# A change to a kernel

A Trainium2 kernel in Tile. Each change is traced through the code before it is run; then its result is given, and at the end why.

## The inputs

From the reference program:

~~~python
D_MODEL = 1024
BATCH = 1
SEQ = 1024
DEPTH = 1
GRID_W = 64
CTX_LEN = 256
HEAD_DIM = 64
W_SC = D_MODEL // 4
W_NA = D_MODEL // 2
NA_HEADS = W_NA // HEAD_DIM
W_CF = D_MODEL // 4
D_MIX = W_SC + W_NA + W_CF
SC_K = 3
CF_K = 31
NA_ROWS = 8
NA_COLS = 16
NORM_EPS = 1e-6
LN_EPS = 1e-5
PROJ_SIZES = [W_SC] * 4 + [W_NA] * 4 + [W_CF] * 3
PROJ_SPLITS = [int(s) for s in np.cumsum(PROJ_SIZES)[:-1]]
D_PROJ = int(sum(PROJ_SIZES))
kernel_name = "hybrid_conv_natten_conformer_dit"
_first_inputs = setup_inputs
_narrow_inputs = setup_inputs
_drawn_inputs = setup_inputs
def setup_inputs(seed: int = 0) -> dict:
    key = jax.random.key(seed)
    ks = jax.random.split(key, 16)
    f32 = jnp.float32
    nrm = lambda k, shape, s: (jax.random.normal(k, shape, f32) * s).astype(f32)
    return {
        "x": nrm(ks[0], (BATCH, SEQ, D_MODEL), 1.0),
        "c": nrm(ks[1], (BATCH, D_MODEL), 1.0),
        "ctx": nrm(ks[2], (BATCH, CTX_LEN, D_MODEL), 1.0),
        "c_ctx": nrm(ks[3], (D_MODEL,), 1.0),
        "norm_g": 1.0 + nrm(ks[4], (DEPTH, D_MODEL), 0.02),
        "w_ada": nrm(ks[5], (DEPTH, D_MODEL, 3 * D_MODEL), 0.5 * D_MODEL ** -0.5),
        "b_ada": nrm(ks[6], (DEPTH, 3 * D_MODEL), 0.02),
        "w_in": nrm(ks[7], (DEPTH, D_MODEL, D_PROJ), D_MODEL ** -0.5),
        "conv_sc": nrm(ks[8], (DEPTH, SC_K, W_SC), SC_K ** -0.5),
        "rpb": nrm(ks[9], (DEPTH, NA_HEADS, 2 * NA_ROWS - 1, 2 * NA_COLS - 1), 0.1),
        "conv_cf": nrm(ks[10], (DEPTH, CF_K, W_CF), CF_K ** -0.5),
        "conv_cf_b": nrm(ks[11], (DEPTH, W_CF), 0.02),
        "ln_cf_g": 1.0 + nrm(ks[12], (DEPTH, W_CF), 0.02),
        "ln_cf_b": nrm(ks[13], (DEPTH, W_CF), 0.02),
        "w_out": nrm(ks[14], (DEPTH, D_MIX, D_MODEL), D_MIX ** -0.5),
        "final_g": 1.0 + nrm(ks[15], (D_MODEL,), 0.02),
    }
def setup_inputs(seed=0):
    import zlib
    import numpy as np
    out = dict(_first_inputs(seed))
    spreads = {}
    factors = {'ctx': 14.622,
     'norm_g': 8.0,
     'b_ada': 4.896,
     'rpb': 200.0,
     'conv_cf_b': 200.0,
     'ln_cf_g': 200.0,
     'ln_cf_b': 200.0,
     'final_g': 24.03,
     'c_ctx': 3.816,
     'conv_cf': 5.678}
    for name, (base, spread) in spreads.items():
        noise = np.random.default_rng([zlib.crc32(name.encode()), seed]).standard_normal(out[name].shape)
        drawn = base * np.exp(spread * noise) if base else spread * noise
        out[name] = __import__('jax').numpy.asarray(drawn.astype(out[name].dtype))
    for name, factor in factors.items():
        out[name] = (out[name] * factor).astype(out[name].dtype)
    return out
def setup_inputs(seed=0):
    out = dict(_narrow_inputs(seed))
    wider = {'rpb': 12.0, 'ln_cf_g': 12.0, 'ln_cf_b': 10.6, 'final_g': 3.26}
    for name, times in wider.items():
        mean = out[name].mean()
        out[name] = (mean + times * (out[name] - mean)).astype(out[name].dtype)
    return out
def setup_inputs(seed=0):
    import zlib
    import numpy as np
    out = dict(_drawn_inputs(seed))
    spreads = {}
    factors = {'ctx': 8.0, 'c_ctx': 8.0}
    for name, (base, spread) in spreads.items():
        noise = np.random.default_rng([zlib.crc32(name.encode()), seed]).standard_normal(out[name].shape)
        drawn = base * np.exp(spread * noise) if base else spread * noise
        out[name] = __import__('jax').numpy.asarray(drawn.astype(out[name].dtype))
    for name, factor in factors.items():
        out[name] = (out[name] * factor).astype(out[name].dtype)
    return out
~~~

## The kernel

This version passes the check below. Parts that the changes do not touch are left out, as marked.

~~~python
from contextlib import ExitStack
import concourse.bass as bass
import concourse.tile as tile
from concourse import mybir
from concourse.masks import make_identity
F32 = mybir.dt.float32
F32R = mybir.dt.float32r
AF = mybir.ActivationFunctionType
ALU = mybir.AluOpType
AX = mybir.AxisListType
PSUM = bass.MemoryType.PSUM
DRAM = bass.MemoryType.DRAM
P = 128
D = 1024
KT = D // P
T = 1024
TC = 256
TA = T + TC
HALF = 512
# ... lines 20 to 22 left out
NTAP = 31
# ... lines 24 to 28 left out
COL0 = (0, 8, 24, 32)
CTYPE = (0, 1, 1, 2)
W = 32
KROWS = 12
WIN = KROWS * W
NKEY = WIN + TC
UROWS = 31
R_CF, R_CFB, R_LNG, R_LNB, R_SC = 0, 62, 64, 66, 68
def f32(ap):
    return ap.bitcast(F32)
class Builder:
    def __init__(self, tc, a, out, es):
        self.tc, self.nc, self.a, self.out, self.es = tc, tc.nc, a, out, es
        self.now, self.coros = 0.0, []
    def pool(self, name, bufs=1, space=None, side=None):
# ... lines 44 to 46 left out
        if side is not None:
            kw["side"] = side
        if space is not DRAM:
            kw["reuse_waits"] = "tile"
# ... lines 51 to 56 stand in the diff
        try:
            gap = next(c[2])
            c[0] = self.now + gap
        except StopIteration:
# ... lines 61 to 72 left out
    def run(self, *gens):
        for g in gens:
            for _ in g:
                self.poll()
    def split(self, hi, lo, src, eng=None):
        nc = self.nc
        nc.scalar.activation(out=hi, in_=src, func=AF.Copy)
        (eng or nc.vector).tensor_tensor(out=lo, in0=src, in1=f32(hi), op=ALU.subtract)
    def column_rows(self, parts):
        rows = self.sp_b.tile([P, P], F32, name="rows", bufs=2)
        r = 0
        for src, k in parts:
            self.nc.sync.dma_start(out=rows[r:r + k], in_=src)
            r += k
        return rows, r
    def columns(self, name, rows):
        nc = self.nc
        rows, n = rows
        ps = self.ps_s.tile([P, 2 * HALF], F32, name="ps_s", tag="s")
        nc.tensor.transpose(out=ps[:, 0:n], in_=rows[0:n, :], identity=self.ident[0:n, 0:n])
        cols = self.cp.tile([P, n], F32, name=name)
        nc.vector.tensor_copy(out=cols, in_=ps[:, 0:n])
        return cols
    def c_parts(self):
        a = self.a
        return [(a["c"].rearrange("o (k p) -> (o k) p", p=P), 8), (a["c_ctx"].rearrange("(k p) -> k p", p=P), 8)]
    def constants(self, crows):
        nc = self.nc
        cp = self.cp
        self.ident = ident = cp.tile([P, P], F32, name="ident")
        make_identity(nc, ident)
        self.mhalf = cp.tile([P, 16], F32, name="mhalf")
        nc.gpsimd.memset(self.mhalf, -0.5)
        cv = self.columns("cvec", crows)
        th = cp.tile([P, 16], F32, name="th")
        nc.scalar.activation(out=th, in_=cv, func=AF.Tanh, scale=0.5)
        nc.vector.scalar_tensor_tensor(out=th, in0=th, scalar=1.0, in1=cv, op0=ALU.add, op1=ALU.mult)
        self.stat = stat = cp.tile([P, KT, 2, 2], F32R, name="stat")
        thv = th.rearrange("p (s k) -> p k s", s=2)
# ... lines 112 to 121 stand in the diff
        nc, a = self.nc, self.a
        self.cols = cols = self.columns("convc", self.column_rows([
            (a["conv_cf"].rearrange("o t (h p) -> (o t h) p", p=P), 62),
            (a["conv_cf_b"].rearrange("o (h p) -> (o h) p", p=P), 2),
# ... lines 126 to 128 left out
        self.half_w = self.cp.tile([P, 62], F32, name="half_w")
        nc.vector.tensor_scalar(out=self.half_w, in0=cols[:, R_CF:R_CF + 62], scalar1=0.5, scalar2=None,
                                op0=ALU.mult)
        self.half_ln = self.cp.tile([P, 4], F32, name="half_ln")
        nc.vector.tensor_scalar(out=self.half_ln, in0=cols[:, R_LNG:R_LNG + 4], scalar1=0.5, scalar2=None,
                                op0=ALU.mult)
    def ada_load(self, k):
        wa = self.sp_w.tile([P, KT, 2, P], F32, name="wa", bufs=3)
        for s in range(2):
            src = self.a["w_ada"][:, s * D + k * P:s * D + (k + 1) * P].rearrange("(k p) n -> p k n", p=P)
            self.nc.sync.dma_start(out=wa[:, :, s, :], in_=src)
        return wa
    def ada_mm(self, k, wa):
        nc = self.nc
        hk = KT // 2
        w = wa.rearrange("p k s n -> p k (s n)")
        pa = self.ps_s.tile([P, 2 * HALF], F32, name="ps_s", tag="s")
        ps = pa[0:4, 0:2 * P]
# ... lines 147 to 153 stand in the diff
                nc.tensor.matmul(ps, lhsT=st, rhs=wh[:, i], start=(kk == 0), stop=False)
                nc.tensor.matmul(ps, lhsT=st, rhs=wl[:, i], start=False, stop=(kk == KT - 1))
        row = self.sp_s.tile([4, 2 * P], F32, name="ada_row")
        nc.scalar.activation(out=row, in_=ps, func=AF.Copy)
        return pa, row
    def ada_cols(self, k, pa, row):
        nc = self.nc
        pt = pa[:, HALF:HALF + 8]
        for s in range(2):
            nc.tensor.transpose(out=pt[:, 4 * s:4 * s + 4], in_=row[:, s * P:(s + 1) * P],
                                identity=self.ident[0:4, 0:4])
        t = self.sp_s.tile([P, 2, 2], F32, name="ada_t")
        nc.vector.tensor_reduce(out=t, in_=pt.rearrange("p (s c h) -> p s c h", s=2, c=2), axis=AX.X, op=ALU.add)
        nc.vector.tensor_scalar(out=self.shift[:, k, :], in0=t[:, 0, :], scalar1=self.mod[:, 8 + k:9 + k],
                                scalar2=None, op0=ALU.add)
        nc.vector.tensor_scalar(out=self.scl[:, k, :], in0=t[:, 1, :], scalar1=self.mod[:, 16 + k:17 + k],
                                scalar2=self.mod[:, k:k + 1], op0=ALU.add, op1=ALU.mult)
    def hsel(self, part, k, t0, n):
        if t0 < T:
            return self.h_lat[part][:, k, t0:t0 + n]
        return self.h_ctx[part][:, k, t0 - T:t0 - T + n]
    def hh(self, k, t0, n):
# ... lines 176 to 185 left out
    def norm_group(self, xs):
        nc = self.nc
        n = len(xs)
        ss = self.sp_s.tile([P, n], F32, name="ss", bufs=4)
        for i, x in enumerate(xs):
            sq = self.sp_s.tile([P, D], F32, name="sq", bufs=1)
            nc.scalar.activation(out=sq, in_=x, func=AF.Square, accum_out=ss[:, i:i + 1])
        self.rstd(ss, ss, 1.0 / D, EPS)
        for i, x in enumerate(xs):
            nc.vector.tensor_scalar(out=x, in0=x, scalar1=ss[:, i:i + 1], scalar2=None, op0=ALU.mult)
# ... lines 196 to 200 left out
    def h_block(self, groups):
        nc = self.nc
        pt = self.ps_t.tile([P, 2 * HALF], F32, name="ps_t", tag="pt")
        for g, (k, xs, t0, src, eng) in enumerate(groups):
            for i, x in enumerate(xs):
                nc.tensor.transpose(out=pt[:, g * HALF + i * P:g * HALF + (i + 1) * P], in_=x[:, k * P:(k + 1) * P],
                                    identity=self.ident)
        for g, (k, xs, t0, src, eng) in enumerate(groups):
            n = len(xs) * P
            ps = pt[:, g * HALF:g * HALF + n]
            scl, shift = self.scl[:, k, src:src + 1], self.shift[:, k, src:src + 1]
            raw = self.sp_h.tile([P, HALF], F32, name="h_raw")[:, 0:n]
            if eng is nc.scalar:
                nc.scalar.activation(out=raw, in_=ps, func=AF.Identity, scale=scl, bias=shift)
            else:
                nc.vector.tensor_scalar(out=raw, in0=ps, scalar1=scl, scalar2=shift, op0=ALU.mult, op1=ALU.add)
            self.split(self.hh(k, t0, n), self.hl(k, t0, n), raw)
    def load_w(self, src, eng=None):
        parts = []
        hk = KT // 2
        for g in range(2):
            wr = self.wp.tile([P, hk, P], F32, name="wr", bufs=2)
            self.nc.sync.dma_start(out=wr, in_=src[g * hk * P:(g + 1) * hk * P].rearrange("(k p) n -> p k n", p=P))
            wh = self.wp.tile([P, hk, P], F32R, name="wh")
            wl = self.wp.tile([P, hk, P], F32R, name="wl")
            self.split(wh, wl, wr, eng or self.nc.gpsimd)
            parts += [(wh[:, i], wl[:, i]) for i in range(hk)]
        return parts
    def mm_k(self, ps, w, k, t0, n):
        nc = self.nc
        wh, wl = w[k]
# ... lines 232 to 244 stand in the diff
            w = self.load_w(self.a["w_in"][:, c0:c0 + P])
            for half in range(2):
                yield from self.proj(w, half * HALF, HALF, lambda ps: sink(half, ps))
        if ctx:
            yield from self.proj(w, T, TC, lambda ps: sink(2, ps))
    def sink_q(self, half, ps):
        nc = self.nc
        src = ps.rearrange("p (r b c) -> p r b c", b=4, c=16)[:, ::-1]
        hi, lo = (self.qn[:, half, i].rearrange("p b (r c) -> p r b c", c=16) for i in range(2))
        nc.scalar.activation(out=hi, in_=src, func=AF.Copy)
        nc.vector.tensor_tensor(out=lo, in0=src, in1=f32(hi), op=ALU.subtract)
    def q_parts(self, h, rb):
        q = self.qp.tile([P, 2, 4, P], F32R, name="qd")
        for d in range(2):
            self.nc.sync.dma_start(out=f32(q[64 * d:64 * d + 64]), in_=f32(self.qn[64 * h:64 * h + 64, rb]))
        return q[:, 0], q[:, 1]
    def sink_k(self, half, ps):
# ... lines 262 to 264 left out
        for h in range(2):
# ... lines 266 to 268 left out
            nc.scalar.activation(out=kk[own], in_=ps[own], func=AF.Copy, scale=s)
            nc.vector.scalar_tensor_tensor(out=kk[oth], in0=ps[own], scalar=s, in1=f32(kk[own]),
                                           op0=ALU.mult, op1=ALU.subtract)
# ... lines 272 to 274 left out
    def silu2(self, out, ps):
        nc = self.nc
        th = self.t2.tile([P, HALF], F32, name="t2", tag="t2")
        nc.scalar.activation(out=th, in_=ps, func=AF.Tanh, scale=0.5)
        nc.vector.scalar_tensor_tensor(out=out, in0=th, scalar=1.0, in1=ps, op0=ALU.add, op1=ALU.mult)
    def sink_v(self, half, ps):
        nc = self.nc
        raw = self.t4.tile([P, T + NTAP - 1], F32, name="t4", tag="t4")[:, 0:T]
        if half == 2:
            nc.scalar.activation(out=raw[:, 0:TC], in_=ps, func=AF.Copy)
        else:
            src = ps.rearrange("p (r c) -> p r c", c=GW)
            dst = raw.rearrange("p (g r c) -> p g r c", g=4, c=W)
            for g in range(4):
                nc.scalar.activation(out=dst[:, g], in_=src[:, :, COL0[g]:COL0[g] + W], func=AF.Copy)
        self.spawn(self.v_chunks(half, raw), 2.0)
    def v_chunks(self, half, raw):
        nc = self.nc
        yield 0.0
        pt = self.ps_t.tile([P, 2 * HALF], F32, name="ps_t", tag="pt")
        n = 2 if half == 2 else 8
        for j in range(n):
            nc.tensor.transpose(out=pt[:, j * P:(j + 1) * P], in_=raw[:, j * P:(j + 1) * P], identity=self.ident)
        self.pe(0.107 * n)
        vt = self.vt.rearrange("p (g j) h e -> p g j h e", j=2)
        if half == 2:
            vsel, g = vt[:, 8:9], 1
        else:
            vsel, g = vt[:, half:8:2], 4
        pv = pt[:, 0:g * 2 * P].rearrange("p (g j h d) -> p g j h d", j=2, h=2, d=DH)
        for j in range(2):
            for h in range(2):
                hi = vsel[:, :, j, h, 64 * h:64 * h + 64]
                lo = vsel[:, :, j, h, 64 - 64 * h:128 - 64 * h]
                nc.scalar.activation(out=hi, in_=pv[:, :, j, h], func=AF.Copy)
                nc.vector.tensor_tensor(out=lo, in0=pv[:, :, j, h], in1=f32(hi), op=ALU.subtract)
    def bias_setup(self):
        nc = self.nc
        NR = 8 * UROWS
# ... lines 314 to 317 left out
        for dst, n, j0, j1, off in ((dpm, 48, 7, 23, 16), (dpr, 31, 0, 31, 0)):
# ... lines 319 to 329 left out
        def fill(u, q0, j0):
            dst = u[q0:q0 + 8].rearrange("q h r j -> (q h r) j")[:, j0:j0 + 16]
            src = mk[0:124].rearrange("p (a j) -> p a j", j=16)[:, 0:16]
# ... lines 333 to 335 left out
        def skew(u, q0, nq, j0, nj, t, n, base):
            src = bass.AP(tensor=t.tensor, offset=t.offset + base, ap=[[n, NR], [-1, nq], [1, nj]])
            dst = u[q0:q0 + nq].rearrange("q h r j -> (h r) q j")[:, :, j0:j0 + nj]
# ... lines 339 to 344 left out
    def bias_tables(self, head):
        nc = self.nc
        for rb in range(2):
            for ct in range(3):
# ... lines 349 to 351 left out
                def ld(p0, np_, c0, n, row):
                    src = bass.AP(tensor=u.tensor, offset=u.offset + (head * UROWS + row) * W,
# ... lines 354 to 361 left out
    def tab(self, rb, ct):
        t, first = self.tabmap[(rb, ct)]
        return t[:, 0:WIN] if first else t[:, NKEY:NKEY + WIN]
    def alloc_tables(self):
        nc = self.nc
        ts = [self.ap_.tile([P, 2 * WIN + TC], F32, name=f"bt{i}") for i in range(3)]
# ... lines 368 to 373 left out
    def attention(self, pair, period):
        blocks = [(h, rb, ct) for h in range(2) for rb in range(2) for ct in range(4)]
        n = len(blocks)
        st = [None] * n
        yb = [self.t2.tile([P, HALF], F32, name="yb", bufs=2) for _ in range(2)]
        for i in range(n + 2):
            t0 = self.now
            if i < n:
                h, rb, ct = blocks[i]
                if rb == 0 and ct == 0:
                    self.bias_tables(2 * pair + h)
                if ct == 0:
                    qv = self.q_parts(h, rb)
# ... lines 387 to 394 stand in the diff
                    po = self.ps_o.tile([P, 2, 2, P], F32, name="po", tag="po")
                self.values(h, rb, ct, st[i - 2], po[:, ct % 2])
                if ct % 2 == 1:
                    self.fold(h, rb, ct // 2, po, yb[rb])
                if h == 1 and ct == 3:
                    self.nc.vector.tensor_tensor(out=yb[rb], in0=yb[rb], in1=self.sg[:, rb * HALF:(rb + 1) * HALF],
                                                 op=ALU.mult)
                    self.put_y(2 + pair, rb, yb[rb])
            yield max(0.0, period - (self.now - t0))
    def fold(self, h, rb, cp, po, yb):
# ... lines 405 to 407 left out
        tmp = self.t2.tile([P, 2, P], F32, name="fold", bufs=1)
        nc.scalar.activation(out=tmp[own], in_=po[oth, :, 0, :], func=AF.Copy)
# ... lines 410 to 412 left out
        nc.vector.tensor_tensor(out=yv, in0=pov[own, 0], in1=tmp[own].rearrange("p b (r c) -> p r b c", c=16),
                                op=ALU.add)
        nc.vector.tensor_tensor(out=yv, in0=pov[own, 1], in1=yv, op=ALU.add)
    def put_y(self, ch, half, src):
        self.nc.sync.dma_start(out=self.yd[ch][:, half * HALF:(half + 1) * HALF], in_=src)
    def scores(self, h, rb, ct, qv):
        nc = self.nc
        t, first = self.tabmap[(rb, CTYPE[ct])]
        ps = self.ps_s.tile([P, 2 * HALF], F32, name="ps_s", tag="s")
        if first:
            win, ctx = ps[:, P:HALF], ps[:, HALF:HALF + TC]
            lo, tb = P, t[:, 0:NKEY]
        else:
            win, ctx = ps[:, HALF:HALF + WIN], ps[:, TC:HALF]
            lo, tb = TC, t[:, WIN:WIN + NKEY]
        c0 = COL0[ct]
        kg = self.kt.rearrange("p h (r c) -> p h r c", c=GW)
        kwin = kg[:, h, 4 * rb:4 * rb + KROWS, c0:c0 + W]
        kctx = self.kt[:, h, T:TA]
# ... lines 432 to 435 left out
        s = ps[:, lo:lo + NKEY]
        mn = self.sm.tile([P, 1], F32, name="mn")
        nc.vector.tensor_tensor_reduce(s, s, tb, op0=ALU.add, op1=ALU.min, scale=1.0, scalar=3e38, accum_out=mn)
# ... lines 439 to 450 stand in the diff
            nc.tensor.transpose(out=pt[:, c * P:(c + 1) * P], in_=pr[:, c * P:(c + 1) * P], identity=self.ident)
        self.pe(0.535)
        pv = pt[:, 0:NKEY].rearrange("p (c q) -> p c q", q=P)
        pw = self.pp.tile([P, 5, 2, P], F32R, name="pw")
        nc.scalar.activation(out=pw[:, :, 0, :], in_=pv, func=AF.Copy)
        nc.vector.tensor_tensor(out=pw[:, :, 1, :], in0=pv, in1=f32(pw[:, :, 0, :]), op=ALU.subtract)
        return pw, first
    def values(self, h, rb, ct, st, po):
        nc = self.nc
        pw, first = st
        c_win, c_ctx = (0, 3) if first else (2, 0)
        for c in range(5):
            if c_win <= c < c_win + 3:
                vi = 4 * ct + rb + c - c_win
# ... lines 465 to 473 left out
    def proj_pair(self, pair, wk=None):
# ... lines 475 to 477 left out
        if wk is None:
            yield from self.proj_lat(1024 + c, self.sink_q)
    def proj_gate(self, pair):
        yield from self.proj_lat(2560 + pair * P, self.sink_gate)
    def attend(self, pair, fill, us):
        n = 18
        self.spawn(self.attention(pair, (us - 3 + 16 * 1.63) / n), 1.0)
        self.run(*fill)
        self.drain()
    def cf_in(self, ct):
        nc = self.nc
        self.u_cf[ct] = u = self.t4.tile([P, T + NTAP - 1], F32, name="t4", tag="t4")
        nc.gpsimd.memset(u[:, 0:15], 0.0)
        nc.gpsimd.memset(u[:, 15 + T:], 0.0)
        th = [None, None]
        def sink_q(half, ps):
            th[half] = self.t2.tile([P, HALF], F32, name="t2", tag="t2")
            nc.scalar.activation(out=th[half], in_=ps, func=AF.Tanh, scale=0.5)
        def sink_p(half, ps):
            nc.vector.scalar_tensor_tensor(out=u[:, 15 + half * HALF:15 + (half + 1) * HALF], in0=th[half],
# ... lines 498 to 512 stand in the diff
        acc = self.acc_cf
        for half in range(2):
            vts = []
            for g in range(2):
                ps = self.ps_z.tile([P, HALF], F32, name="ps_z", tag="z")
                for i in range(2):
                    tt = half * 4 + g * 2 + i
                    for ct in range(2):
                        nc.tensor.transpose(out=ps[:, (2 * i + ct) * P:(2 * i + ct + 1) * P],
                                            in_=acc[ct][:, tt * P:(tt + 1) * P], identity=self.ident)
                st = self.sm.tile([P, 2, 6], F32, name="bnst")
                mv = self.sm.tile([P, 2, 2], F32, name="bnmv")
                for i in range(2):
                    nc.vector.bn_stats(out=st[:, i], in_=ps[:, i * 256:(i + 1) * 256])
                    nc.vector.bn_aggr(out=mv[:, i], in_=st[:, i])
                rs = self.sm.tile([P, 2], F32, name="bnrs")
                self.rstd(rs, mv[:, :, 1], 1.0, LN_EPS)
                vt = self.t2.tile([P, HALF], F32, name="t2", tag="t2")
# ... lines 531 to 536 left out
                yield 3.0
            for ct in range(2):
                ps = self.ps_z.tile([P, HALF], F32, name="ps_z", tag="z")
                for j in range(4):
                    src = vts[j // 2][:, (j % 2) * 256 + ct * P:(j % 2) * 256 + (ct + 1) * P]
                    nc.tensor.transpose(out=ps[:, j * P:(j + 1) * P], in_=src, identity=self.ident)
                th = self.t2.tile([P, HALF], F32, name="t2", tag="t2")
                nc.scalar.activation(out=th, in_=ps, func=AF.Tanh, scale=self.half_ln[:, ct:ct + 1],
                                     bias=self.half_ln[:, 2 + ct:3 + ct])
                s1 = acc[ct][:, half * HALF:(half + 1) * HALF]
                nc.vector.tensor_scalar(out=s1, in0=ps, scalar1=self.cols[:, R_LNG + ct:R_LNG + ct + 1],
                                        scalar2=self.cols[:, R_LNB + ct:R_LNB + ct + 1], op0=ALU.mult, op1=ALU.add)
                nc.vector.scalar_tensor_tensor(out=s1, in0=th, scalar=1.0, in1=s1, op0=ALU.add, op1=ALU.mult)
                self.pe(0.43)
                yield 3.0
    def gated_out(self, c0, ch, val, scale):
        def sink(half, ps):
            sg = self.t2.tile([P, HALF], F32, name="t2", tag="t2")
            self.silu2(sg, ps)
# ... lines 556 to 562 stand in the diff
        nc.gpsimd.memset(m[:, T + 1:T + 2], 0.0)
        hs = [None, None]
        def sink_h(half, ps):
            hs[half] = self.t2.tile([P, HALF], F32, name="t2", tag="t2")
            nc.scalar.activation(out=hs[half], in_=ps, func=AF.Copy)
        def sink_c(half, ps):
            nc.vector.tensor_tensor(out=m[:, 1 + half * HALF:1 + (half + 1) * HALF], in0=ps, in1=hs[half],
# ... lines 570 to 575 stand in the diff
            a = self.t2.tile([P, HALF], F32, name="t2", tag="t2")
            t0 = half * HALF
            nc.vector.tensor_scalar(out=a, in0=m[:, t0:t0 + HALF], scalar1=w[0], scalar2=None, op0=ALU.mult)
            for t in (1, 2):
                nc.vector.scalar_tensor_tensor(out=a, in0=m[:, t0 + t:t0 + t + HALF], scalar=w[t], in1=a,
                                               op0=ALU.mult, op1=ALU.add)
# ... lines 582 to 587 stand in the diff
        yield from self.gated_out(3584 + ct * P, 6 + ct, lambda half: acc[:, half * HALF:(half + 1) * HALF], 0.25)
# ... lines 589 to 595 stand in the diff
            nc.tensor.matmul(ps[0:4, 0:P], lhsT=st, rhs=w[k][1], start=False, stop=(k == KT - 1))
        row = self.t2.tile([4, HALF], F32, name="t2", tag="t2")[:, 0:P]
        nc.scalar.activation(out=row, in_=ps[0:4, 0:P], func=AF.Copy)
        nc.sync.dma_start(out=self.gd[:, q * P:(q + 1) * P], in_=row[0:2])
        self.pe(0.9)
        yield
    def load_y(self, ch, pool):
        raw = self.fr.tile([P, T], F32, name="fraw")
        self.nc.sync.dma_start(out=raw, in_=self.yd[ch])
        yh = pool.tile([P, T], F32R, name=f"yh{ch}")
        yl = pool.tile([P, T], F32R, name=f"yl{ch}")
        self.split(yh, yl, raw)
        self.y[ch] = (yh, yl)
    def load_wout(self, half, pool):
        wh = pool.tile([P, KT, HALF], F32R, name=f"woh{half}")
        wl = pool.tile([P, KT, HALF], F32R, name=f"wol{half}")
        for q in range(4):
            raw = self.fr.tile([P, 2, HALF], F32, name="fraw")
            src = self.a["w_out"][q * 256:(q + 1) * 256, half * HALF:(half + 1) * HALF]
            self.nc.sync.dma_start(out=raw, in_=src.rearrange("(k p) n -> p k n", p=P))
            self.split(wh[:, 2 * q:2 * q + 2], wl[:, 2 * q:2 * q + 2], raw, self.nc.gpsimd)
        return wh, wl
    def final(self, half, w, lp):
        nc = self.nc
        wh, wl = w
        cs = slice(half * HALF, (half + 1) * HALF)
        order = (2, 3, 4, 5, 0, 1, 6, 7)
        for tt in range(8):
# ... lines 624 to 630 left out
            if half == 0:
                xt = lp.tile([P, D], F32, name="xres", bufs=8)
                self.xres.append(xt)
                self.fss.append(lp.tile([P, 2], F32, name="fss", bufs=8))
# ... lines 635 to 656 left out
    def build(self):
        nc, tc, es = self.nc, self.tc, self.es
        ent = es.enter_context
        self.dp = ent(self.pool("dram", 1, DRAM))
        self.yd = [self.dp.tile([P, T], F32, name=f"yd{i}") for i in range(8)]
        self.gd = self.dp.tile([2, D], F32, name="gd")
        self.cp = ent(self.pool("const", 1, side="left"))
        inp = ExitStack()
        self.hp = inp.enter_context(self.pool("hpool", 1, side="left"))
        self.wp = inp.enter_context(self.pool("wpool", 4, side="left"))
        self.h_lat = [self.hp.tile([P, KT, T], F32R, name=f"h{i}") for i in range(2)]
        self.shift = self.cp.tile([P, KT, 2], F32, name="shift")
        self.scl = self.cp.tile([P, KT, 2], F32, name="scl")
        att = ExitStack()
        e, r = inp.enter_context, att.enter_context
        self.ps_s = r(self.pool("ps_s", 1, PSUM, side="left"))
# ... lines 673 to 679 stand in the diff
            q = st.enter_context
            self.sp_x = q(self.pool("sp_x", 10, side="right"))
            self.sp_w = q(self.pool("sp_w", 2, side="right"))
            self.sp_s = q(self.pool("sp_s", 2, side="right"))
            self.sp_h = q(self.pool("sp_h", 3, side="right"))
# ... lines 685 to 729 stand in the diff
        self.t4 = e(self.pool("t4", 4, side="left"))
        self.t2 = e(self.pool("t2", 4, side="left"))
        self.ap_ = r(self.pool("attn", 1, side="right"))
        self.pp = r(self.pool("pp", 2, side="right"))
        self.qp = r(self.pool("qp", 2, side="right"))
        self.alloc_tables()
        self.pair_alloc()
# ... lines 737 to 761 stand in the diff
        with ExitStack() as st:
            e = st.enter_context
            self.fp = e(self.pool("fp", 1, side="right"))
# ... lines 765 to 773 left out
            self.gate = self.lp.tile([P, D], F32, name="gate")
            self.fgam = self.lp.tile([P, D], F32, name="fgam")
            nc.scalar.dma_start(out=self.fgam, in_=self.a["final_g"].partition_broadcast(P))
            nc.scalar.dma_start(out=self.gate, in_=self.a["b_ada"][0, 2 * D:3 * D].partition_broadcast(P))
            for i in range(2):
                part = self.lp.tile([P, D], F32, name="gpart")
                nc.scalar.dma_start(out=part, in_=self.gd[i].partition_broadcast(P))
                nc.vector.tensor_tensor(out=self.gate, in0=self.gate, in1=part, op=ALU.add)
# ... lines 782 to 785 left out
_INS = ["x", "c", "ctx", "c_ctx", "norm_g", "w_ada", "b_ada", "w_in", "conv_sc", "rpb", "conv_cf", "conv_cf_b",
        "ln_cf_g", "ln_cf_b", "w_out", "final_g"]
_SHAPE = {"x": (T, D), "ctx": (TC, D), "w_ada": (D, 3 * D), "w_in": (D, NPROJ), "w_out": (D, D), "rpb": (120, 31)}
def kernel(**inputs):
# ... lines 790 to 794 left out
    for name in _INS:
        v = np.ascontiguousarray(inputs[name])
        if name in _SHAPE:
            v = v.reshape(_SHAPE[name])
# ... lines 799 to 805 stand in the diff
~~~

## The check

Each version is built for the chip and then run in the instruction-level simulator with its race detector on. The run must end, and the outputs must be finite and agree with the reference within bounds. A version can fail by a data race, a semaphore race, a deadlock, NaN or inf, wrong values, a read of memory that it has not written, or a refusal by the build. The simulator fills memory that was never written with NaN and refuses most reads of bytes that still belong to an earlier tile. Tile gives a tile its slot at its first write; tiles of one tag take their slots in the order in which the code first writes them, while other ready work may be reordered; a deadlock over slots is found when the kernel is built.

## Change 1, to the kernel above

~~~diff
--- before.py
+++ after.py
@@ -51,6 +51,10 @@
         return self.tc.tile_pool(name=name, bufs=bufs, **kw)
     def pe(self, us):
         self.now += us
+    def after_pe(self, ins):
+        self.tc.add_manual_dep(ins.ins, self.last.ins.name,
+                               mybir.DependencyInfo(mybir.DependencyClass.NoSync, mybir.DependencyReason.DATA),
+                               reason="order")
     def spawn(self, gen, delay=0.0):
         self.coros.append([self.now + delay, len(self.coros), gen])
     def step(self, c):
@@ -112,10 +116,13 @@
         nc.scalar.activation(out=stat[:, :, :, 0], in_=thv, func=AF.Copy, scale=0.5)
         nc.vector.scalar_tensor_tensor(out=stat[:, :, :, 1], in0=thv, scalar=0.5, in1=f32(stat[:, :, :, 0]),
                                        op0=ALU.mult, op1=ALU.subtract)
-    def constants_mod(self):
-        nc, a = self.nc, self.a
-        self.mod = self.columns("modc", self.column_rows([(a["norm_g"].rearrange("o (k p) -> (o k) p", p=P), 8),
-                                         (a["b_ada"][:, 0:2 * D].rearrange("o (k p) -> (o k) p", p=P), 16)]))
+    def mod_parts(self):
+        a = self.a
+        return [(a["norm_g"].rearrange("o (k p) -> (o k) p", p=P), 8),
+                (a["b_ada"][:, 0:2 * D].rearrange("o (k p) -> (o k) p", p=P), 16)]
+    def constants_mod(self, rows):
+        nc = self.nc
+        self.mod = self.columns("modc", rows)
         nc.vector.tensor_scalar(out=self.mod[:, 16:24], in0=self.mod[:, 16:24], scalar1=1.0, scalar2=None,
                                 op0=ALU.add)
     def constants_conv(self):
@@ -147,7 +154,7 @@
         for g in range(2):
             wh = self.sp_w.tile([P, hk, 2 * P], F32R, name="wah")
             wl = self.sp_w.tile([P, hk, 2 * P], F32R, name="wal")
-            self.split(wh, wl, w[:, g * hk:(g + 1) * hk])
+            self.split(wh, wl, w[:, g * hk:(g + 1) * hk], (nc.vector, nc.gpsimd)[g])
             for i in range(hk):
                 kk = g * hk + i
                 st = self.stat[:, kk].rearrange("p s h -> p (s h)")
@@ -232,13 +239,13 @@
         hh, hl = self.hh(k, t0, n), self.hl(k, t0, n)
         nc.tensor.matmul(ps, lhsT=wh, rhs=hh, start=(k == 0), stop=False)
         nc.tensor.matmul(ps, lhsT=wh, rhs=hl, start=False, stop=False)
-        nc.tensor.matmul(ps, lhsT=wl, rhs=hh, start=False, stop=(k == KT - 1))
+        self.last = nc.tensor.matmul(ps, lhsT=wl, rhs=hh, start=False, stop=(k == KT - 1))
         self.pe(0.65 * n / HALF)
     def proj(self, w, t0, n, sink):
         ps = self.ps_z.tile([P, HALF], F32, name="ps_z", tag="z")[:, 0:n]
         for k in range(KT):
             self.mm_k(ps, w, k, t0, n)
-            yield
+            yield 1
         sink(ps)
     def proj_lat(self, c0, sink, ctx=False, w=None):
         if w is None:
@@ -387,8 +394,6 @@
                 st[i] = self.scores(h, rb, ct, qv)
             if 1 <= i <= n:
                 st[i - 1] = self.transposed(*blocks[i - 1], *st[i - 1])
-            if i < n:
-                self.normalise(*st[i])
             if i >= 2:
                 h, rb, ct = blocks[i - 2]
                 if ct % 2 == 0:
@@ -439,12 +444,10 @@
         pr = self.pp.tile([P, NKEY], F32, name="pr")
         sm = self.sm.tile([P, 1], F32, name="sm")
         nc.scalar.activation(out=pr, in_=s, func=AF.Exp, scale=-1.0, bias=mn, accum_out=sm)
-        return pr, first, sm
-    def normalise(self, pr, first, sm):
-        nc = self.nc
         nc.vector.reciprocal(out=sm, in_=sm)
         nc.gpsimd.tensor_scalar(out=pr, in0=pr, scalar1=sm, scalar2=0.5, op0=ALU.mult, op1=ALU.mult)
-    def transposed(self, h, rb, ct, pr, first, sm):
+        return pr, first
+    def transposed(self, h, rb, ct, pr, first):
         nc = self.nc
         pt = self.ps_t.tile([P, 2 * HALF], F32, name="ps_t", tag="pt")
         for c in range(5):
@@ -498,15 +501,24 @@
                                            scalar=1.0, in1=ps, op0=ALU.add, op1=ALU.mult)
         yield from self.proj_lat(3328 + ct * P, sink_q)
         yield from self.proj_lat(3072 + ct * P, sink_p)
-    def cf_conv(self, ct, gap):
-        nc = self.nc
-        u = self.u_cf[ct]
-        self.acc_cf[ct] = acc = self.t4.tile([P, T + NTAP - 1], F32, name="t4", tag="t4")[:, 0:T]
-        nc.vector.tensor_scalar(out=acc, in0=u[:, 0:T], scalar1=self.half_w[:, ct:ct + 1],
-                                scalar2=self.cols[:, R_CFB + ct:R_CFB + ct + 1], op0=ALU.mult, op1=ALU.add)
-        for t in range(1, NTAP):
-            nc.vector.scalar_tensor_tensor(out=acc, in0=u[:, t:t + T], scalar=self.half_w[:, 2 * t + ct:2 * t + ct + 1],
-                                           in1=acc, op0=ALU.mult, op1=ALU.add)
+    def cf_conv(self):
+        nc = self.nc
+        for ct in range(2):
+            u = self.u_cf.pop(ct)
+            self.acc_cf[ct] = acc = self.t4.tile([P, T + NTAP - 1], F32, name="t4", tag="t4")[:, 0:T]
+            self.after_pe(nc.vector.tensor_scalar(
+                out=acc, in0=u[:, 0:T], scalar1=self.half_w[:, ct:ct + 1],
+                scalar2=self.cols[:, R_CFB + ct:R_CFB + ct + 1], op0=ALU.mult, op1=ALU.add))
+            yield 1
+            for t in range(1, NTAP):
+                self.after_pe(nc.vector.scalar_tensor_tensor(
+                    out=acc, in0=u[:, t:t + T], scalar=self.half_w[:, 2 * t + ct:2 * t + ct + 1],
+                    in1=acc, op0=ALU.mult, op1=ALU.add))
+                yield 1
+    def conv_part(self, n, gap):
+        for _ in range(n):
+            if next(self.conv, 0) == 0:
+                return
             yield gap
     def cf_norm(self):
         nc = self.nc
@@ -556,7 +568,7 @@
             self.nc.vector.scalar_tensor_tensor(out=sg, in0=val(half), scalar=scale, in1=sg, op0=ALU.mult, op1=ALU.mult)
             self.put_y(ch, half, sg)
         yield from self.proj_lat(c0, sink)
-    def sc_branch(self, ct):
+    def sc_in(self, ct):
         nc = self.nc
         m = self.t4.tile([P, T + NTAP - 1], F32, name="t4", tag="t4")
         nc.gpsimd.memset(m[:, 0:1], 0.0)
@@ -570,6 +582,10 @@
                                     op=ALU.mult)
         yield from self.proj_lat(ct * P, sink_h)
         yield from self.proj_lat(512 + ct * P, sink_c)
+        self.m_sc[ct] = m
+    def sc_mid(self, ct):
+        nc = self.nc
+        m = self.m_sc.pop(ct)
         w = [self.cols[:, R_SC + 2 * t + ct:R_SC + 2 * t + ct + 1] for t in range(3)]
         acc = [None, None]
         def sink_b(half, ps):
@@ -582,6 +598,9 @@
             nc.vector.tensor_tensor(out=a, in0=ps, in1=a, op=ALU.mult)
             acc[half] = a
         yield from self.proj_lat(256 + ct * P, sink_b)
+        self.a_sc[ct] = acc
+    def sc_out(self, ct):
+        acc = self.a_sc.pop(ct)
         yield from self.gated_out(768 + ct * P, ct, lambda half: acc[half], 0.5)
     def cf_out(self, ct):
         acc = self.acc_cf[ct]
@@ -589,7 +608,7 @@
     def ada_gate(self, q):
         nc = self.nc
         ps = self.ps_z.tile([P, HALF], F32, name="ps_z", tag="z")
-        w = self.load_w(self.a["w_ada"][:, 2 * D + q * P:2 * D + (q + 1) * P], nc.vector)
+        w = self.load_w(self.a["w_ada"][:, 2 * D + q * P:2 * D + (q + 1) * P])
         for k in range(KT):
             st = self.stat[:, k].rearrange("p s h -> p (s h)")
             nc.tensor.matmul(ps[0:4, 0:P], lhsT=st, rhs=w[k][0], start=(k == 0), stop=False)
@@ -673,7 +692,7 @@
         self.ps_t = r(self.pool("ps_t", 1, PSUM, side="left"))
         self.ps_z = e(self.pool("ps_z", 3, PSUM, side="right"))
         self.ps_o = e(self.pool("ps_o", 1, PSUM, side="right"))
-        self.u_cf, self.acc_cf = {}, {}
+        self.u_cf, self.acc_cf, self.m_sc, self.a_sc = {}, {}, {}, {}
         hc = r(self.pool("hctx", 1, side="right"))
         self.h_ctx = [hc.tile([P, KT, TC], F32R, name=f"hc{i}") for i in range(2)]
         with ExitStack() as st:
@@ -685,45 +704,60 @@
             self.sp_b = q(self.pool("sp_b", 1, side="right"))
             zb = [self.ps_z.tile([P, HALF], F32, name="ps_z", tag="z") for _ in range(3)]
             zb.append(self.ps_o.tile([P, 2, 2, P], F32, name="po", tag="po").rearrange("p a b c -> p (a b c)"))
-            cvec = self.column_rows(self.c_parts())
+            wload = lambda c: self.load_w(self.a["w_in"][:, c:c + P])
+            crows = self.column_rows(self.c_parts())
             x0 = self.norm_load(self.a["x"][0:HALF], 4)
-            was = {0: self.ada_load(0)}
-            self.constants(cvec)
+            mrows = self.column_rows(self.mod_parts())
+            was = [self.ada_load(0)]
+            self.constants(crows)
             self.norm_group(x0)
-            ws = [self.load_w(self.a["w_in"][:, c:c + P]) for c in (1024, 1536)]
-            self.constants_mod()
-            was[1] = self.ada_load(1)
+            ws = [wload(1024)]
+            self.constants_mod(mrows)
+            was.append(self.ada_load(1))
+            ws.append(wload(1536))
             x1 = self.norm_load(self.a["x"][HALF:T], 4)
-            pr = self.ada_mm(0, was[0])
-            self.ada_cols(0, *pr)
-            self.h_block([(0, x0, 0, 0, nc.scalar)])
-            for k in range(KT + 2):
+            def A(k):
+                self.pr = self.ada_mm(k, was[k])
                 if k + 2 < KT:
-                    was[k + 2] = self.ada_load(k + 2)
-                if k == 4:
+                    was.append(self.ada_load(k + 2))
+            def M(k, half):
+                if 0 <= k < KT:
+                    for i in range(2):
+                        self.mm_k(zb[2 * i + half], ws[i], k, half * HALF, HALF)
+            def a(k):
+                return (k, x0, 0, 0, nc.scalar)
+            def b(k):
+                return (k, x1, HALF, 0, nc.vector)
+            A(0)
+            self.ada_cols(0, *self.pr)
+            self.h_block([a(0)])
+            A(1)
+            M(0, 0)
+            self.ada_cols(1, *self.pr)
+            self.h_block([a(1)])
+            self.norm_group(x1)
+            M(1, 0)
+            self.h_block([b(0)])
+            for k in range(1, KT + 2):
+                if k + 1 < KT:
+                    A(k + 1)
+                if k == 5:
                     x2 = self.norm_load(self.a["ctx"], 2)
+                if k == 6:
+                    self.norm_group(x2)
+                M(k - 1, 1)
+                if k > 1:
+                    M(k, 0)
+                gr = []
+                if k < KT:
+                    gr.append(b(k))
                 if k + 1 < KT:
-                    pr = self.ada_mm(k + 1, was[k + 1])
-                if k == 0:
-                    self.norm_group(x1)
-                if k >= 2:
-                    for i in range(2):
-                        self.mm_k(zb[2 * i + 1], ws[i], k - 2, HALF, HALF)
-                if k == 5:
-                    self.norm_group(x2)
+                    self.ada_cols(k + 1, *self.pr)
+                    gr.append(a(k + 1))
+                if gr:
+                    self.h_block(gr)
                 if k >= 6:
                     self.h_block([(2 * k - 12, x2, T, 1, nc.scalar), (2 * k - 11, x2, T, 1, nc.vector)])
-                if k < KT:
-                    for i in range(2):
-                        self.mm_k(zb[2 * i], ws[i], k, 0, HALF)
-                groups = []
-                if k + 1 < KT:
-                    self.ada_cols(k + 1, *pr)
-                    groups.append((k + 1, x0, 0, 0, nc.scalar))
-                if 0 <= k - 1 < KT:
-                    groups.insert(0, (k - 1, x1, HALF, 0, nc.vector))
-                if groups:
-                    self.h_block(groups)
             self.constants_conv()
             self.bias_setup()
         self.sm = e(self.pool("small", 4, side="left"))
@@ -737,25 +771,28 @@
         for half in range(2):
             self.sink_q(half, zb[half])
             self.sink_k(half, zb[2 + half])
+        g = self.ada_gate
         self.run(self.proj_pair(0, ws[1]), self.proj_gate(0))
         self.drain()
-        self.attend(0, [self.cf_in(0), self.ada_gate(0), self.cf_in(1)], 43.2)
+        self.attend(0, [self.cf_in(0), g(0), self.cf_in(1)], 43)
+        self.conv = self.cf_conv()
         self.pair_alloc()
-        self.spawn(self.cf_conv(0, 1.2))
+        self.spawn(self.conv_part(21, 1.7))
         self.run(self.proj_pair(1))
         self.drain()
-        self.attend(1, [self.proj_gate(1), self.ada_gate(1), self.sc_branch(0), self.ada_gate(2)], 54)
+        self.attend(1, [self.proj_gate(1), g(1), self.sc_in(0), g(2), self.sc_mid(0)], 43.5)
         self.pair_alloc()
-        self.spawn(self.cf_conv(1, 1.2))
+        self.spawn(self.conv_part(21, 1.7))
         self.run(self.proj_pair(2))
         self.drain()
-        self.spawn(self.cf_norm(), 4.0)
-        self.attend(2, [self.proj_gate(2), self.ada_gate(3), self.sc_branch(1), self.ada_gate(4)], 57)
+        self.attend(2, [self.proj_gate(2), g(3), self.sc_out(0), g(4), self.sc_in(1)], 43.5)
         self.pair_alloc()
+        self.spawn(self.conv_part(20, 1.7))
         self.run(self.proj_pair(3))
         self.drain()
-        self.attend(3, [self.proj_gate(3), self.ada_gate(5), self.cf_out(0)], 22)
-        self.run(self.ada_gate(6), self.cf_out(1), self.ada_gate(7))
+        self.spawn(self.cf_norm(), 6.0)
+        self.attend(3, [self.proj_gate(3), g(5), self.sc_mid(1), self.sc_out(1)], 36)
+        self.run(g(6), self.cf_out(0), g(7), self.cf_out(1))
         att.close()
         self.y = {}
         early, late = (2, 3, 4, 5, 0, 1), (6, 7)
@@ -799,7 +836,7 @@
         arrays[f"in_{name}"] = v
         aps[name] = nc.dram_tensor(f"in_{name}", v.shape, F32, kind="ExternalInput").ap()
     out = nc.dram_tensor("out_x", (T, D), F32, kind="ExternalOutput").ap()
-    with tile.TileContext(nc) as tc, tc.manual_schedule(engines={mybir.EngineType.PE, mybir.EngineType.DVE}), ExitStack() as es:
+    with tile.TileContext(nc) as tc, tc.manual_schedule(engines={mybir.EngineType.PE}), ExitStack() as es:
         Builder(tc, aps, out, es).build()
     r = run_bass_kernel_spmd(nc, [arrays], core_ids=[0])
     return np.asarray(r.results[0]["out_x"]).reshape(1, T, D)
~~~

### Trace

1. The hunks, in order.
 - `after_pe`: a NoSync edge between a given instruction and `self.last`.
 - `mod_parts`/`constants_mod(rows)`: the "rows" load is issued earlier.
 - `ada_mm`: group 1's subtract moves to gpsimd.
 - `mm_k` stores `self.last`; `proj` yields 1.
 - attention: `normalise` is folded into `scores`.
 - `cf_conv`: one generator over both `ct`, one op per `next`, driven by `conv_part`; tag "t4".
 - `sc_branch` is split into `sc_in`, `sc_mid`, `sc_out`; `m_sc` holds a "t4" tile, `a_sc` two "t2" tiles.
 - `ada_gate`: the split engine becomes the default gpsimd.
 - build: the prologue order (`zb`, `was`, `ws`, `h_block`), then the order and pacing of the four pairs.
 - `kernel`: DVE leaves `manual_schedule`; PE stays.

2. `rows`: "rows" has bufs=2. `crows` and `mrows` are both live before `constants(crows)` transposes the first. That fills two slots, and the third use in `constants_conv` comes after both are consumed. This closes.

3. GpSimd operands. `split(wh, wl, ..., nc.gpsimd)` subtracts `wa` and `wah`, both `sp_w` tiles in SBUF. The moved normalisation works on `pr` and `sm`, also SBUF. The Trainium skill's PSUM page bars GpSimd from PSUM only, and no PSUM operand appears. The new signature `transposed(h, rb, ct, pr, first)` matches `return pr, first` and the call `*st[i - 1]`. `values` unpacks `pw, first`. Closed.

4. Prologue indices.
 - `A(0)` appends `was[2]`, since `was` already holds 0 and 1. `A(k+1)` for k=1 uses `was[2]`. The last, `A(7)`, runs at k=6. "wa" has bufs=3, and each load is issued after the matmul of an older tile.
 - `M(0,0)` follows `h_block([a(0)])`. `M(k,0)` at k=2 follows a(2), made at the end of k=1.
 - `M(k-1,1)` at k=1 reads b(0), made just before the loop. At k=8, `M(7,1)` reads b(7), made at k=7, and `M(8,0)` is skipped by the range test.
 - Half 0: `M(0,0)` and `M(1,0)` before the loop, then k=2..7, giving eight. Half 1: k=1..8 gives 0..7. The accumulation flags go by `k == 0` and `k == KT - 1`, and each `zb` entry is its own PSUM tile.
 - x2 blocks: k=6..9 gives context blocks 0..7. `norm_group(x2)` runs at k=6 before use.
 Each h tile is written before it is read.

5. The count in `conv_part`: `cf_conv` yields once per op, 31 per `ct`, 62 in all. Parts are 21 + 21 + 20 = 62. After the first part, 21 ops on acc0 are out. The second part emits ops 22..31 on acc0 and 1..11 on acc1. The third emits 12..31 on acc1. `cf_norm` is spawned after the third drain, so every op is emitted first. Values are complete.

6. Is "t2" (4 slots) overfilled by `a_sc`? Two halves live from `sc_mid(0)` through `proj_pair(2)` to `sc_out(0)`. `sink_gate`, whose body is left out, and an `ada_gate` row are short uses. In `sc_out`, th and sg make four; half 0 releases acc[0] before half 1. `cf_norm` holds two vt tiles plus th, and is paced to finish around when `sc_mid(1)` begins its sinks. No permanent hold shows here.

7. "t4" (4 slots): who holds them, pair by pair?
 - After attend 0: u0, u1.
 - `proj_pair(1)` with 21 conv ops: u0, u1, acc0. One slot is left for the `raw` tiles of `sink_v`, which rotate: each is released by its `v_chunks` transposes on PE, spawned 2.0 later.
 - attend 1: `sc_in(0)` takes the fourth with m0; `sc_mid(0)` reads it last and frees it.
 - `proj_pair(2)`: u0, u1, acc0 plus one for raw. At op 31 u0 is done; acc1 begins with op 32. Held afterwards: u1, acc0, acc1.
 - attend 2 ends with `sc_in(1)`: m1. Held: u1, acc0, acc1, m1, which is all four.

8. `proj_pair(3)` then calls `sink_v`, whose `raw = self.t4.tile(... tag="t4")` is a fifth tile. Which of the four can be released in time?
 - m1's last reader is `sc_mid(1)`, in attend 3.
 - acc0 and acc1 are read by `cf_norm` and `cf_out`, in attend 3 and later.
 - u1's last reader is conv op 62, the only one emitted during this projection.
 So raw's first write on ACT must wait for op 62.

9. When is op 62 emitted? The part has 20 ops at gap 1.7, so the last comes about 19 × 1.7 = 32.3 µs of PE count after the first. One half-projection costs 8 × 0.65 = 5.2, the context 2.6. Lines 475–477 are left out, but the printed tail ends the pair with `yield from self.proj_lat(1024 + c, self.sink_q)`. The k and v projections therefore stand before it. With k first (13.0), v half 0 sinks at about 18.2, and `v_chunks` puts its transposes on PE near 20.2. By then about 12 conv ops are out. All of v is finished by about 26, so ops 17 onward fall in the q projection whichever of k and v is first.

10. Can op 62 nevertheless run ahead of those transposes? On data alone yes: it reads only u1, acc1 and `half_w`, and DVE is no longer in program order. The new line decides: `self.tc.add_manual_dep(ins.ins, self.last.ins.name, ...)`, under the name `after_pe`, orders the op behind `self.last`. At op 62 that is a matmul of the q projection. NoSync carries no semaphore, but it still orders the schedule.

11. The cycle, with PE kept in program order by `manual_schedule(engines={PE})`:
 - the v half-0 transposes wait for ACT to write `raw`;
 - `raw` waits for a t4 slot, thus for u1's release;
 - u1's release waits for conv op 62;
 - op 62 waits for a q matmul of `proj_pair(3)`;
 - that matmul stands after the v transposes in PE's order.
 Would a later raw or other t4 tile help? No: tiles of the tag take slots in code order and no other holder ends earlier. In `proj_pair(1)` and `proj_pair(2)` the same edge is harmless, because one slot stays free for raw.

12. Remaining places. `g(q)` covers 0..7 across the attends and the tail: 0, 1, 2, 3, 4, 5, 6, 7. `sc_out(0)` and `sc_out(1)` each follow their `sc_mid`. `ada_gate`'s `wr`, `wh`, `wl` remain SBUF, so gpsimd is legal. Nothing fails earlier than step 11.

13. Weighing: the one finding is the slot cycle in `proj_pair(3)`. It does not depend on hardware timing, only on emission order, and a deadlock over slots appears when the kernel is built, before any value can be wrong. The residual doubt is how the manual edge's direction is taken; its name and arguments point to the order used above. The forecast is a deadlock.

Verdict before the run: it deadlocks (chance of passing: 8 in 100).

### Result

The version deadlocked.

~~~text
DeadlockException: Deadlock detected!
Tile wr_4893 (needed by I-4894, InstDMACopy from kernel.py::230) is waiting for a slot of tag 'wr' (without tag= or offset=, a tile's tag is its name) of pool 'wpool' (bufs=2); all of that tag's slots are held by wr_4605, wr_4611.
Tile wh_4607 (needed by I-4609, InstActivation from kernel.py::83) is waiting for a slot of tag 'wh' (without tag= or offset=, a tile's tag is its name) of pool 'wpool' (bufs=4); all of that tag's slots are held by wh_4384, wh_4390, wh_4524, wh_4530.
Tile t4_4422 (needed by I-4423, InstActivation from kernel.py::296) is waiting for a slot of tag 't4' (without tag= or offset=, a tile's tag is its name) of pool 't4' (bufs=4); all of that tag's slots are held by t4_1523, t4_1950, t4_3265, t4_3907.
If the tiles on a line above must be live at the same time, raise bufs= for their tag or give some of them another tag.
  line 839, in kernel: with tile.TileContext(nc) as tc, tc.manual_schedule(engines={mybir.EngineType.PE}), ExitStack() as es:
~~~

## Trying a fix

Steps 7 to 11 found it: t4_4422 is the raw tile of sink_v in proj_pair(3), and t4_1523, t4_1950, t4_3265, t4_3907 are u1, acc0, acc1, m1. The wr and wh lines queue behind the stalled PE. m1 must not be held across that projection.

~~~diff
--- before.py
+++ after.py
@@ -786,5 +786,5 @@
         self.run(self.proj_pair(2))
         self.drain()
-        self.attend(2, [self.proj_gate(2), g(3), self.sc_out(0), g(4), self.sc_in(1)], 43.5)
+        self.attend(2, [self.proj_gate(2), g(3), self.sc_out(0), g(4)], 23)
         self.pair_alloc()
         self.spawn(self.conv_part(20, 1.7))
@@ -792,5 +792,5 @@
         self.drain()
         self.spawn(self.cf_norm(), 6.0)
-        self.attend(3, [self.proj_gate(3), g(5), self.sc_mid(1), self.sc_out(1)], 36)
+        self.attend(3, [self.proj_gate(3), g(5), self.sc_in(1), self.sc_mid(1), self.sc_out(1)], 36)
         self.run(g(6), self.cf_out(0), g(7), self.cf_out(1))
         att.close()
~~~

During proj_pair(3) only u1, acc0 and acc1 hold t4, so the raw tiles rotate through the fourth slot as in the earlier pairs; m1 then takes u1's or that slot. The new risk is tag t2: sc_in(1) keeps two hs tiles while cf_norm may keep two vt tiles and need th. With 36 kept, the hs tiles come where the sc_mid(1) tiles came, near cf_norm's end. No space is added; a hidden second fault remains possible. Chance of passing: 82 in 100.

The patched version passed the check.

The run confirms that with `self.sc_in(1)` in the last attend the kernel builds and its outputs agree; the patched version was not run on a chip. The patch cures the fault by shortening m1's life. It gives up the overlap of `sc_in(1)` with the third pair's attention. The pacing value 23 was not tested apart from the move, and the t2 worry was only an estimate. The build's message gives the four holders only as numbers; that they are u1, acc0, acc1 and m1 is read from the order of the code. No other printed place needs the same mending.

## Why change 1 failed

The rule is the slot rule: a tile's first write waits until a slot of its tag is released, and PE keeps code order under `manual_schedule(engines={mybir.EngineType.PE})`. It comes from how Tile places tiles, and the build's message shows the wait for the slot; the order on PE and the edge of `after_pe` are read from the code. Before the change `sc_branch(1)` ended inside the third attend, so no m tile crossed into `proj_pair(3)`; `cf_conv(1)` was emitted in full before it, so u1 had no reader left to come; and no conv op was tied to `self.last`.

On a chip. The build stops while the instructions are being ordered, so no program exists and nothing reaches a chip.

The trace in hindsight. The forecast was right. Steps 7 to 11 decided it. Step 4 is false in "each load is issued after the matmul of an older tile": `was[1]` is loaded before `A(0)`; three slots still suffice. Step 2 stands: both `self.columns` calls precede the third use of "rows" in `constants_conv`. Step 9's placing of k and v before q rested on left-out lines of `proj_pair`, and step 6's pacing of `cf_norm` was an estimate. Step 9's times are rough too: they leave out `self.pe(0.107 * n)` of the v transposes, and `c[0] = self.now + gap` counts each gap from the moment of emission, so the ops come somewhat later than 1.7 apart; op 62 still comes after the v transposes. The runs settle the doubt on t4: the patched version keeps `after_pe` and passes once m1 is gone. That `after_pe` orders the op behind `self.last` is consistent with them, not named by them.

To carry over. When a change lets a tile live from one phase into the next, count the holders of its tag at every later first write of that tag, and where they fill the tag, check that some holder can end without an instruction that is itself ordered behind the waiter, be it by data, by an engine's queue or by a manual dependency.
